# A change to a kernel

A Trainium2 kernel in raw Bass. Each change is traced through the code before it is run; then its result is given, and at the end why.

## The inputs

From the reference program:

~~~python
D_MODEL = 2048
BATCH = 1
SEQ = 256
DEPTH = 1
N_META = 16
BLOCK_Q = 128
D_MIX = D_MODEL
D_ATTN = D_MIX // 2
D_CONV = D_MIX - D_ATTN
ATTN_HEAD_DIM = 128
N_ATTN_HEADS = D_ATTN // ATTN_HEAD_DIM
CONV_GROUP_DIM = 128
N_CONV_GROUPS = D_CONV // CONV_GROUP_DIM
GROUP_DIM = 128
N_GROUPS = D_MIX // GROUP_DIM
CONV_WIDTH = 3
D_FF = -(-8 * D_MODEL // (3 * 256)) * 256
D_IN = 3 * D_ATTN + 3 * D_CONV + N_ATTN_HEADS
EPS = 1e-6
NEG = -1e30
HEAD_DIM = 128
ATTN_WIDTH = D_MODEL // 2
ATTN_HEADS = ATTN_WIDTH // HEAD_DIM
POOL_WIDTH = D_MODEL // 2
POOL_WINDOWS = (2, 4, 8, 16)
POOL_GROUPS = len(POOL_WINDOWS)
POOL_GROUP_WIDTH = POOL_WIDTH // POOL_GROUPS
DILATED_PATTERNS = ((128, 1), (512, 4), (2048, 16))
SUB_BLOCK = 128
D_FF_2 = 4 * D_MODEL
ROPE_THETA = 10000.0
LN_EPS = 1e-5
DEEPNORM_ALPHA = (2.0 * DEPTH) ** 0.25
DEEPNORM_BETA = (8.0 * DEPTH) ** -0.25
IN_WIDTH = 3 * ATTN_WIDTH + POOL_WIDTH + 2 * D_MODEL
_drawn_inputs = setup_inputs
def setup_inputs(seed=0):
    out = dict(first_inputs(seed))
    for name, value in second_inputs(seed + 1).items():
        if name != "x":
            out[name + "_2"] = value
    return out
def setup_inputs(seed=0):
    import zlib
    import numpy as np
    out = dict(_drawn_inputs(seed))
    spreads = {}
    factors = {'out_gain': 3.715,
     'norm_ffn': 5.068,
     'final_norm': 2.877,
     'pool_scale_2': 4.137,
     'ln_mix_b_2': 2.691,
     'ln_ff_b_2': 2.769}
    for name, (base, spread) in spreads.items():
        noise = np.random.default_rng([zlib.crc32(name.encode()), seed]).standard_normal(out[name].shape)
        drawn = base * np.exp(spread * noise) if base else spread * noise
        out[name] = __import__('jax').numpy.asarray(drawn.astype(out[name].dtype))
    for name, factor in factors.items():
        out[name] = (out[name] * factor).astype(out[name].dtype)
    return out
~~~

## The kernel

This version passes the check below. Parts that the changes do not touch are left out, as marked.

~~~python
from contextlib import ExitStack
import numpy as np
import concourse.bass as bass
from concourse import mybir
F32 = mybir.dt.float32
F32R = mybir.dt.float32r
I32 = mybir.dt.int32
ALU = mybir.AluOpType
ACT = mybir.ActivationFunctionType
AX_X = mybir.AxisListType.X
P = 128
D = 2048
KT = D // P
SEQ = 256
META = 16
TOK = META + SEQ
HEADS = 8
D_FF1 = 5632
D_FF2 = 8192
NEG = -1e30
RMS_EPS = 1e-6
LN_EPS = 1e-5
ALPHA = 2.0 ** 0.25
SCALE = float(P) ** -0.5
UNIT_K = 2
# ... lines 26 to 32 stand in the diff
GROUPS1 = (12, 12, 12, 8)
GROUPS2 = (16, 16, 16, 16)
KEYS1 = (META + P, TOK)
KEYS2 = (P, SEQ)
PARAMS = {}
_at = 0
for _name, _n in (("norm_mix", KT), ("out_gain", KT), ("norm_ffn", KT), ("final_norm", KT),
                  ("conv_w", 24), ("pool_scale", 8), ("ln_mix_g", KT), ("ln_mix_b", KT),
                  ("ln_ff_g", KT), ("ln_ff_b", KT), ("b_f", 1)):
# ... lines 42 to 44 left out
C_IDENT, C_FREQ, C_SIGN, C_RAMP = 0, P, P + 1, P + 2
# ... lines 46 to 49 left out
class Engine:
    def __init__(self, sem):
        self.sem, self.count, self.steps = sem, 0, []
    def do(self, make, *waits):
        self.count += 1
        self.steps.append((waits, make, self.sem, 1))
        return Ticket(self.sem, self.count)
    def quiet(self, make, *waits):
        self.steps.append((waits, make, None, 0))
    def load(self, make, sem, value, *waits):
        self.steps.append((waits, make, sem, 16))
        return Ticket(sem, value)
    def wait(self, *waits):
        self.steps.append((waits, None, None, 0))
    def now(self):
        return Ticket(self.sem, self.count)
    def play(self, eng):
        reached = {}
        for waits, make, sem, by in self.steps:
            for t in waits:
                if t is not None and t.value > reached.get(id(t.sem), 0):
# ... lines 71 to 78 left out
        self.ap, self.free, self.held, self.age = ap, (), False, 0
    def release(self, *tickets):
        self.free, self.held = tickets, False
class Ring:
    def __init__(self, aps):
        self.slots, self.turn = [Slot(a) for a in aps], 0
    def lend(self, aps, *free):
        lent = [Slot(a) for a in aps]
        for s in lent:
            s.free = free
        self.slots += lent
        return lent
    def take_back(self, lent):
        assert not any(s.held for s in lent)
        self.slots = [s for s in self.slots if s not in lent]
        return [t for s in lent for t in s.free]
    def take(self):
        free = [s for s in self.slots if not s.held]
        assert free, "no slot is free"
        s = min(free, key=lambda x: x.age)
        self.turn += 1
        s.age, s.held = self.turn, True
        return s
def two_blocks(nc, w, tokens, params, consts, mask1, mask2, positions, out):
    with ExitStack() as ctx:
# ... lines 104 to 107 left out
        h = sb("h", [P, KT, TOK])
        a_op = sb("a_op", [P, KT, 2, TOK], F32R)
        b_op = sb("b_op", [P, KT, 2, SEQ], F32R)
# ... lines 111 to 113 left out
        q = sb("q", [P, HEADS, SEQ])
        k = sb("k", [P, HEADS, TOK])
        v = sb("v", [P, 3, HEADS * P])
        ytile = sb("ytile", [P, KT, SEQ])
        probs = sb("probs", [P, 2, SEQ + TOK])
        probs_t = sb("probs_t", [P, 2 * SEQ])
        probs_t2 = sb("probs_t2", [META, P])
# ... lines 121 to 124 left out
        row = sb("row", [P, TOK])
# ... lines 126 to 128 left out
        acc = sb("acc", [P, TOK])
        acc2 = sb("acc2", [P, SEQ])
        csum = turn_tab[0:HEADS, 0:TOK]
        cneg = masks[0:HEADS, sum(KEYS1):sum(KEYS1) + TOK]
        cq = sb("cq", [P, 2, HEADS])
        gms = sb("gms", [P, KT, 2])
        work = Ring([sb(f"work{i}", [P, TOK])[:, :] for i in range(8)])
        tiny = Ring([sb(f"tiny{i}", [P, 6, 16])[:, :, :] for i in range(4)])
# ... lines 137 to 144 stand in the diff
        s_h = [sem(f"tokens_landed{i}") for i in range(KT // 2)]
        s_par, s_con, s_mask = sem("params_landed"), sem("consts_landed"), sem("masks_landed")
        s_pos, s_out = sem("positions_landed"), sem("outputs_stored")
        ident = con[:, C_IDENT:C_IDENT + P]
        def p_col(name, i):
            c = PARAMS[name] + i
            return par[:, c:c + 1]
        clock, asked = [0], [0]
        later_work = []
        def later(n, fn):
            asked[0] += 1
            later_work.append((clock[0] + n, asked[0], fn))
# ... lines 157 to 162 left out
        def staged(steps, gap=1):
            if next(steps, None) is not None:
                later(gap, lambda: staged(steps, gap))
        def need(book, key):
            while book.get(key) is None:
# ... lines 168 to 179 left out
        stream("w_in", KT, [0])
        order.extend(("w_f", 0, u, True) for u in range(2))
        stream("w_in", KT, range(1, 12))
        stream("w_out", KT, range(4))
        base = 0
        for n in GROUPS1:
            stream("w_gu", KT, range(base // 2, (base + n) // 2))
# ... lines 187 to 189 left out
        stream("w_in_2", KT, range(10))
        order.extend(("w_pool", 0, u, False) for u in range(2))
        stream("w_in_2", KT, range(10, 12))
# ... lines 193 to 195 left out
        stream("w_in_2", KT, range(12, 16))
# ... lines 197 to 199 left out
        stream("w_out_2", KT, range(4))
        base = 0
        for n in GROUPS2:
            stream("w_ff1", KT, range(base // 4, (base + n) // 4))
# ... lines 204 to 211 left out
        after = dict(zip(split_of, split_of[SPLIT - 1:]))
        loaded, landed, hi_done, lo_done = 0, {}, {}, {}
# ... lines 214 to 222 left out
        def raw_done(n, *readers):
            raw_free[n % RAW] = readers
            raw_read.add(n)
            load_units()
        def split_hi(n):
            if n is not None and n not in hi_done:
                i, j = n % RAW, place[n]
                hi_done[n] = act.do(lambda e: e.copy(w_hi[:, j, :], raw[:, i, :]), landed[n], *split_free[j])
        def split_lo(n):
            if n is not None and n not in lo_done:
                split_hi(n)
                i, j = n % RAW, place[n]
                lo_done[n] = dve.do(lambda e: e.tensor_tensor(
                    w_lo[:, j, :], raw[:, i, :], w_hi[:, j, :].bitcast(F32), ALU.subtract), hi_done[n])
                raw_done(n, hi_done[n], lo_done[n])
        unit_at = [0]
        def product(n_units, kt_of, moving, ready, tiles, width=P * BLOCK):
            per_unit = UNIT // width
            n_tiles = width // P
            banks = [None] * n_tiles
            for n in range(n_units):
                unit = unit_at[0]
                split_lo(unit)
                ahead = after.get(unit)
                j, last = place[unit], n == n_units - 1
                for t in range(n_tiles):
# ... lines 249 to 252 left out
                    cols, finish = tiles[t]
                    n_col = cols.stop - cols.start
                    if n == 0:
                        banks[t] = out_banks.take()
                    bank = banks[t]
                    for i in range(per_unit):
                        start, stop = n == 0 and i == 0, last and i == per_unit - 1
                        kt = kt_of(n, i)
# ... lines 261 to 267 stand in the diff
                                mm.reverse()
                        else:
                            mm = [(bank.ap[:, 0:n_col], wh, a_hi), (bank.ap[:, 0:n_col], wh, a_lo),
                                  (bank.ap[:, 0:n_col], wl, a_hi)]
                        for x, (o, s, m) in enumerate(mm):
                            tail = x == len(mm) - 1
                            def make(e, o=o, s=s, m=m, a=start and x == 0, z=stop and tail):
                                return e.matmul(o, s, m, start=a, stop=z, skip_group_check=True)
                            if tail and (stop or (t == n_tiles - 1 and i == per_unit - 1)):
                                done = pe.do(make, *waits)
                            else:
                                pe.quiet(make, *waits)
                    if last:
                        staged(finish(bank, done))
# ... lines 282 to 284 left out
        def from_a(kt, cols):
            return (a_op[:, kt, 0, cols], a_op[:, kt, 1, cols], a_op[:, kt, :, cols])
        def from_b(kt, cols):
            return (b_op[:, kt, 0, :], b_op[:, kt, 1, :], b_op[:, kt, :, :])
        REAL, ALL, CONV = slice(META, TOK), slice(0, TOK), slice(META - 2, TOK)
        def joined(bank, done):
            s = work.take()
            y = s.ap[:, 0:SEQ]
            t = act.do(lambda e: e.copy(y, bank.ap[:, SEQ:2 * SEQ]), done, *s.free)
            t = dve.do(lambda e: e.tensor_tensor(y, y, bank.ap[:, 0:SEQ], ALU.add), t)
            bank.release(t)
            return s, y, t
        def split_to(dst_hi, dst_lo, src, scale, *waits):
            if scale is None:
                t = act.do(lambda e: e.copy(dst_hi, src), *waits)
                return dve.do(lambda e: e.tensor_tensor(dst_lo, src, dst_hi.bitcast(F32), ALU.subtract), t)
            t = act.do(lambda e: e.activation(dst_hi, src, ACT.Copy, scale=scale), *waits)
            return dve.do(lambda e: e.scalar_tensor_tensor(
                dst_lo, src, scale, dst_hi.bitcast(F32), ALU.mult, ALU.subtract), t)
        def sums_to_rows(bank, col, src, starts, *waits):
            for n, s in enumerate(starts):
                t = pe.do(lambda e, n=n, s=s: e.matmul(bank.ap[:, col + n:col + n + 1], src[:, s:s + P],
                                                       ones[:, 0:1], start=True, stop=True),
                          *waits, *bank.free)
            return t
        def rsqrt(ms, y, scratch, *waits):
            t = dve.do(lambda e: e.reciprocal(scratch, ms), *waits)
            t = act.do(lambda e: e.activation(y, scratch, ACT.Sqrt), t)
            t = dve.do(lambda e: e.tensor_tensor(scratch, y, y, ALU.mult), t)
            t = dve.do(lambda e: e.tensor_tensor(scratch, scratch, ms, ALU.mult), t)
            t = dve.do(lambda e: e.tensor_scalar(scratch, scratch, -0.5, 1.5, ALU.mult, ALU.add), t)
            return dve.do(lambda e: e.tensor_tensor(y, y, scratch, ALU.mult), t)
        def rows_to_bank(bank, cols, starts, at, *waits):
            for col, s in zip(cols, starts):
                d = work.take()
                dg = d.ap[:, 0:P]
                t = dve.do(lambda e, col=col, dg=dg: e.tensor_scalar(dg, ident, col, None, ALU.mult),
                           *waits, *d.free)
                t = pe.do(lambda e, dg=dg, s=s: e.matmul(bank.ap[:, at + s:at + s + P], ones[:, :], dg,
# ... lines 324 to 330 stand in the diff
            ms, y, z = ty.ap[:, 0, 0:n], ty.ap[:, 1, 0:n], ty.ap[:, 2, 0:n]
            t = dve.do(lambda e: e.tensor_scalar(ms, bank.ap[:, 0:n], 1.0 / D, RMS_EPS, ALU.mult, ALU.add),
# ... lines 333 to 345 stand in the diff
            if first:
                acc_ready[0] = act.do(lambda e: e.activation(dst, src, ACT.Square), *waits, pe.now(), pool.now())
                return
            s = work.take()
            t = act.do(lambda e: e.activation(s.ap[:, 0:n], src, ACT.Square), *waits, *s.free)
            acc_ready[0] = pool.do(lambda e: e.tensor_tensor(dst, dst, s.ap[:, 0:n], ALU.add),
                                   t, acc_ready[0])
            s.release(acc_ready[0])
        got_h = []
        def load_h(i):
            got_h.append(sp.load(lambda e: e.dma_start(h[:, 2 * i:2 * i + 2, :], tokens[:, 2 * i:2 * i + 2, :]),
# ... lines 357 to 365 left out
        for i in range(3, KT // 2):
            load_h(i)
        got_con = sp.load(lambda e: e.dma_start(con[:, :], consts), s_con, 16)
        got_mask = sp.load(lambda e: e.dma_start(masks[:, 0:sum(KEYS1)], mask1), s_mask, 16)
        made_ones = pool.do(lambda e: e.memset(ones[:, :], 1.0))
        cleared = pool.do(lambda e: e.memset(probs[:, :, :], 0.0))
        a_ready = {}
        def first_operand(kt):
            a_ready[kt] = split_to(a_op[:, kt, 0, :], a_op[:, kt, 1, :], h[:, kt, :], p_col("norm_mix", kt),
                                   got_h[kt // 2], got_par)
        def first_square(kt):
            add_square(h[:, kt, :], kt == 0, acc[:, :], got_h[kt // 2])
        split_lo(0)
        first_operand(0)
        first_operand(1)
        split_lo(1)
        first_operand(2)
        first_operand(3)
        split_lo(2)
        for kt in range(4, KT):
# ... lines 386 to 395 stand in the diff
            def finish(bank, done):
                while row_ready[0] is None:
                    step()
                k_ready[hd] = dve.do(lambda e: e.tensor_tensor(k[:, hd, :], bank.ap[:, 0:TOK], row[:, :], ALU.mult),
                                     done, row_ready[0])
                bank.release(k_ready[hd])
                yield
            return ALL, finish
        def finish_q(hd):
            def finish(bank, done):
                s, y, t = joined(bank, done)
                yield True
                q_ready[hd] = dve.do(lambda e: e.scalar_tensor_tensor(
                    q[:, hd, :], y, SCALE, row[:, REAL], ALU.mult, ALU.mult), t, row_ready[0])
                s.release(q_ready[hd])
            return REAL, finish
        def to_v(hd, src_slot, src, t, n_full, rest):
            bank = side_banks.take()
            for n in range(n_full):
                t2 = pe.do(lambda e, n=n: e.transpose(bank.ap[:, n * P:(n + 1) * P], src[:, n * P:(n + 1) * P], ident),
                           t, got_con, *bank.free)
            if rest:
                t2 = pe.do(lambda e: e.transpose(bank.ap[0:rest, n_full * P:(n_full + 1) * P],
                                                 src[:, n_full * P:n_full * P + rest], ident))
            src_slot.release(t2)
            f = act.do(lambda e: e.copy(v[:, 0:n_full, hd * P:(hd + 1) * P],
                                        bank.ap[:, 0:n_full * P].rearrange("p (n d) -> p n d", d=P)), t2)
            if rest:
                f = act.do(lambda e: e.copy(v[0:rest, n_full, hd * P:(hd + 1) * P],
                                            bank.ap[0:rest, n_full * P:(n_full + 1) * P]), t2)
            bank.release(f)
            v_ready[hd] = f
        def finish_v(hd):
            def finish(bank, done):
                s = work.take()
                t = dve.do(lambda e: e.tensor_tensor(s.ap, bank.ap[:, 0:TOK], row[:, :], ALU.mult),
                           done, row_ready[0], *s.free)
# ... lines 433 to 435 left out
                to_v(hd, s, s.ap, t, 2, META)
            return ALL, finish
        c_ready = [None]
        H8 = slice(0, HEADS)
        def finish_f(bank, done):
            s1, s2, s3 = work.take(), work.take(), work.take()
            z, e1, m = s1.ap[H8, :], s2.ap[H8, :], s3.ap[H8, :]
            bf = par[H8, PARAMS["b_f"]:PARAMS["b_f"] + 1]
            t = dve.do(lambda e: e.tensor_tensor(z, bank.ap[H8, 0:TOK], row[H8, :], ALU.mult),
                       done, row_ready[0], *s1.free)
            bank.release(t)
            t = dve.do(lambda e: e.tensor_scalar(z, z, bf, None, ALU.add), t)
# ... lines 448 to 452 left out
            t2 = dve.do(lambda e: e.memset(m, 1.0), *s3.free)
            t = dve.do(lambda e: e.tensor_tensor_scan(csum, m, z, 0.0, ALU.mult, ALU.add), t, t2)
# ... lines 455 to 458 left out
            def turn():
# ... lines 460 to 471 left out
        product(2, lambda n, i: 8 * n + i, from_a, a_of, [(ALL, finish_f)], width=P)
# ... lines 473 to 478 left out
        def softmax(slot, spans, t, counts, *more):
            ty = tiny.take()
            mx, l, r = ty.ap[:, 0, 0:2], ty.ap[:, 1, 0:2], ty.ap[:, 2, 0:2]
            for i, (a, n) in enumerate(spans):
                t = dve.do(lambda e, i=i, a=a, n=n: e.reduce_max(mx[:, i:i + 1], slot.ap[:, a:a + n], AX_X), t, *ty.free)
# ... lines 484 to 498 left out
            ty.release(t)
            return t
        y_ready, ms_ready = {}, {}
        def group_square(g):
            s = work.take()
            y = s.ap[:, 0:SEQ]
            t = act.do(lambda e: e.activation(y, ytile[:, g, :], ACT.Square), y_ready[g], *s.free)
            def sums():
                b = side_banks.take()
                t2 = sums_to_rows(b, 0, s.ap, (0, P), t)
                s.release(t2)
                ms_ready[g] = dve.do(lambda e: e.tensor_scalar(gms[:, g, :], b.ap[:, 0:2], 1.0 / P, RMS_EPS,
                                                               ALU.mult, ALU.add), t2)
                b.release(ms_ready[g])
            later(3, sums)
        probs_t_free = [()]
        q_cols = (0, KEYS1[0])
        def head1(hd):
            state = {}
            def scores():
                b, s = side_banks.take(), prob_ring.take()
                sel = con[H8, hd:hd + 1].to_broadcast([HEADS, P])
                for i in range(2):
                    n, o = KEYS1[i], q_cols[i]
                    pe.quiet(lambda e, i=i, n=n, o=o: e.matmul(
                        b.ap[:, o:o + n], q[:, hd, i * P:(i + 1) * P], k[:, hd, 0:n], start=True, stop=False),
                        q_ready[hd], k_ready[hd], *b.free)
                    t = pe.do(lambda e, n=n, o=o: e.matmul(b.ap[:, o:o + n], sel, cneg[:, 0:n],
                                                           start=False, stop=True), c_ready[0])
                spans = ((0, KEYS1[0]), (SEQ, KEYS1[1]))
                for i, (a, n) in enumerate(spans):
                    o = q_cols[i]
                    t = dve.do(lambda e, i=i, a=a, n=n, o=o: e.scalar_tensor_tensor(
                        s.ap[:, a:a + n], b.ap[:, o:o + n], cq[:, i, hd:hd + 1], masks[:, o:o + n],
                        ALU.add, ALU.add), t, c_ready[0], got_mask, cleared, *s.free)
                b.release(t)
# ... lines 535 to 559 stand in the diff
                                             stop=True, skip_group_check=True))
                probs_t_free[0] = (t,)
                y_ready[hd] = act.do(lambda e: e.copy(ytile[:, hd, :], bo.ap[:, 0:SEQ]), t)
# ... lines 563 to 570 stand in the diff
            n = 2 * len(groups)
            ms = gms[:, groups[0]:groups[-1] + 1, :].rearrange("p g i -> p (g i)")
            y, z = ty.ap[:, 1, 0:n], ty.ap[:, 2, 0:n]
            t = rsqrt(ms, y, z, *[ms_ready[g] for g in groups], *ty.free)
            def one(x, g):
                b = side_banks.take()
                t2 = rows_to_bank(b, [ty.ap[:, 1, 2 * x + i:2 * x + i + 1] for i in range(2)], (0, P), 0, t)
                if x == len(groups) - 1:
                    ty.release(dve.now())
                later(1, lambda: scaled_group(g, b, t2))
            def scaled_group(g, b, t2):
                s = work.take()
                yn = s.ap[:, 0:SEQ]
                t3 = dve.do(lambda e: e.tensor_tensor(yn, ytile[:, g, :], b.ap[:, 0:SEQ], ALU.mult), t2, *s.free)
                b.release(t3)
                b_ready[g] = split_to(b_op[:, g, 0, :], b_op[:, g, 1, :], yn, p_col("out_gain", g), t3, *waits)
                s.release(b_ready[g])
            for x, g in enumerate(groups):
# ... lines 589 to 595 stand in the diff
                s = work.take()
                y = s.ap[:, 0:CONV_TOK]
                t = dve.do(lambda e: e.tensor_tensor(y, bank.ap[:, 0:CONV_TOK], row[:, CONV], ALU.mult), done, *s.free)
                bank.release(t)
                if what == "gate_c":
                    conv["gc", j] = (s, y, t)
                    return
                yield True
# ... lines 604 to 608 left out
                o = work.take()
                u = o.ap[:, 0:SEQ]
                t = dve.do(lambda e: e.tensor_scalar(u, y[:, 0:SEQ], p_col("conv_w", j), None, ALU.mult), t, *o.free)
                for tap in (1, 2):
                    t = dve.do(lambda e, tap=tap: e.scalar_tensor_tensor(
                        u, y[:, tap:tap + SEQ], p_col("conv_w", 8 * tap + j), u, ALU.mult, ALU.add), t)
                s.release(t)
                conv["u", j] = (o, u, t)
            def finish_b(bank, done):
                s, y, t = joined(bank, done)
                yield True
                t = pool.do(lambda e: e.tensor_tensor(y, y, row[:, REAL], ALU.mult), t)
# ... lines 621 to 624 left out
                g = HEADS + j
# ... lines 626 to 629 left out
                if j in (3, 7):
                    later(5, lambda: normed_groups(list(range(g - 3, g + 1))))
# ... lines 632 to 636 left out
        def into_h(j, bank, done, first_scale=None):
            hr = h[:, j, REAL]
            old = (h_ready[j],) if j in h_ready else ()
            if first_scale is None:
                t = dve.do(lambda e: e.tensor_tensor(hr, hr, bank.ap[:, 0:SEQ], ALU.add), done, *old)
            else:
                t = dve.do(lambda e: e.scalar_tensor_tensor(hr, hr, first_scale, bank.ap[:, 0:SEQ],
                                                            ALU.mult, ALU.add), done, *old)
            t = dve.do(lambda e: e.tensor_tensor(hr, hr, bank.ap[:, SEQ:2 * SEQ], ALU.add), t)
            bank.release(t)
            h_ready[j] = t
            return t
        def finish_norm_tile(j, gain, waits_a):
            def run(bank, done):
                t = into_h(j, bank, done)
                yield True
                a_ready[j] = split_to(a_op[:, j, 0, REAL], a_op[:, j, 1, REAL], h[:, j, REAL],
                                      p_col(gain, j), t, waits_a)
# ... lines 655 to 678 stand in the diff
            a_ready[kt] = None
        row_ready[0] = None
        for b in range(4):
            product(U, kt_plain, from_b, b_of, [finish_norm_tile(4 * b + i, "norm_ffn", a_free) for i in range(4)])
        def finish_gate_up(slot, what, keep, b_free):
            def finish(bank, done):
                s, y, t = joined(bank, done)
                yield True
                while row_ready[0] is None:
                    step()
                t = dve.do(lambda e: e.tensor_tensor(y, y, row[:, REAL], ALU.mult), t, row_ready[0])
# ... lines 690 to 702 left out
        def angles():
            s1, s2, s3 = work.take(), work.take(), work.take()
            ang, n, r = (s.ap[:, 0:SEQ] for s in (s1, s2, s3))
            freq, sign = con[:, C_FREQ:C_FREQ + 1], con[:, C_SIGN:C_SIGN + 1]
            got = sp.load(lambda e: e.dma_start(n.bitcast(I32), positions), s_pos, 16, *s2.free)
            for _ in range(12):
                yield True
            t = dve.do(lambda e: e.tensor_copy(ang, n.bitcast(I32)), got, *s1.free)
# ... lines 711 to 717 left out
            for c in (part1, part2, part3):
                t = dve.do(lambda e, c=c: e.scalar_tensor_tensor(ang, n, -c, ang, ALU.mult, ALU.add), t)
# ... lines 720 to 722 left out
            ts = act.do(lambda e: e.activation(sinr, ang, ACT.Sin), t, pe.now())
# ... lines 724 to 726 left out
            t = dve.do(lambda e: e.tensor_scalar(ang, ang, -1.0, float(np.pi / 2), ALU.mult, ALU.add), t)
# ... lines 728 to 733 left out
        later(40, lambda: staged(angles()))
        def scaled_angles():
            while row_ready[0] is None:
                step()
            t1, t2 = turned["angles"]
            dve.do(lambda e: e.tensor_tensor(cosr, cosr, row[:, REAL], ALU.mult), t1, t2, row_ready[0])
            return dve.do(lambda e: e.tensor_tensor(sinr, sinr, row[:, REAL], ALU.mult))
        keep = {}
        base = 0
        for gi, n in enumerate(GROUPS1):
# ... lines 744 to 751 left out
            def finish_down(j):
                def add(bank, done):
# ... lines 754 to 766 left out
        def finish_rope(dst, hd, book):
            def finish(bank, done):
# ... lines 769 to 775 left out
                t2 = act.do(lambda e: e.copy(w_[64:128, :], y[0:64, :]))
                yield True
                t3 = dve.do(lambda e: e.tensor_tensor(y, y, cosr, ALU.mult), t2, rope_ready[0])
                t2 = pool.do(lambda e: e.tensor_tensor(w_, w_, sinr, ALU.mult), t2, rope_ready[0])
# ... lines 780 to 784 left out
        def finish_v2(hd):
            def finish(bank, done):
                s, y, t = joined(bank, done)
                yield True
                t = dve.do(lambda e: e.tensor_tensor(y, y, row[:, REAL], ALU.mult), t, row_ready[0])
# ... lines 790 to 797 left out
        def residual(j):
            t = dve.do(lambda e: e.scalar_tensor_tensor(h[:, j, REAL], h[:, j, REAL], p_col("final_norm", j),
                                                        row[:, REAL], ALU.mult, ALU.mult),
                       row_ready[0], h_ready[j], a_ready[j], act.now())
            h_ready[j] = t
        for j in range(KT):
            later(1 + 2 * j, lambda j=j: residual(j))
# ... lines 805 to 807 left out
        def head2(hd):
            state = {}
            cols = (0, KEYS2[0])
            spans = ((0, KEYS2[0]), (KEYS2[0], KEYS2[1]))
            def scores():
                b, s = side_banks.take(), prob_ring.take()
# ... lines 814 to 818 left out
                t = dve.do(lambda e: e.scalar_tensor_tensor(s.ap[:, 0:P + SEQ], b.ap[:, 0:P + SEQ], SCALE,
                                                            masks[:, 0:P + SEQ], ALU.mult, ALU.add),
# ... lines 821 to 823 left out
                state.update(s=s, t=softmax(s, spans, t, counts))
            def turn():
                s, t = state["s"], state["t"]
                bt = side_banks.take()
                for x, a in enumerate((0, P, 2 * P)):
                    t2 = pe.do(lambda e, a=a: e.transpose(bt.ap[:, a:a + P], s.ap[:, a:a + P], ident), t, *bt.free)
                s.release(t2)
                f = act.do(lambda e: e.copy(probs_t[:, 0:3 * P], bt.ap[:, 0:3 * P]), t2, *probs_t_free[0])
                bt.release(f)
                state["t"] = f
            def values():
                bo = side_banks.take()
                hs = slice(hd * P, (hd + 1) * P)
                pe.quiet(lambda e: e.matmul(bo.ap[:, 0:SEQ], v[:, 0, hs], probs_t[:, 0:SEQ], start=True, stop=False,
                                            skip_group_check=True), state["t"], v_ready[hd], *bo.free)
                t = pe.do(lambda e: e.matmul(bo.ap[:, P:SEQ], v[:, 1, hs], probs_t[:, SEQ:3 * P], start=False,
                                             stop=True, skip_group_check=True))
                probs_t_free[0] = (t,)
                s = work.take()
                y = s.ap[:, 0:SEQ]
                f = act.do(lambda e: e.copy(y, bo.ap[:, 0:SEQ]), t, *s.free)
                bo.release(f)
# ... lines 846 to 853 stand in the diff
        pool_ready = {}
        def finish_u(j):
            g = j // 2
            win = POOL_WINDOWS[g]
            def finish(bank, done):
                s, y, t = joined(bank, done)
                yield True
                x = work.take()
                tz = pool.do(lambda e: e.memset(x.ap[:, 0:META], 0.0), *x.free)
                t = dve.do(lambda e: e.tensor_tensor(x.ap[:, REAL], y, row[:, REAL], ALU.mult), t, *x.free)
                s.release(t)
                src, lo, span, t = x, 0, 1, (t, tz)
                while span < win:
                    lo += span
                    o = work.take()
                    t = (pool.do(lambda e, o=o, src=src, lo=lo, span=span: e.tensor_tensor(
                        o.ap[:, lo:TOK], src.ap[:, lo:TOK], src.ap[:, lo - span:TOK - span], ALU.add), *t, *o.free),)
# ... lines 871 to 875 left out
                dst = ytile[:, 8 + j, :]
                ramp = con[:, C_RAMP + 16 * g:C_RAMP + 16 * (g + 1)]
                t1 = dve.do(lambda e: e.scalar_tensor_tensor(dst, src.ap[:, REAL], 1.0 / win, x.ap[:, REAL],
                                                             ALU.mult, ALU.subtract), *t)
                t2 = dve.do(lambda e: e.tensor_tensor(src.ap[:, META:2 * META], src.ap[:, META:2 * META], ramp, ALU.mult), t1)
                pool_ready[j] = dve.do(lambda e: e.tensor_tensor(dst[:, 0:META], src.ap[:, META:2 * META],
                                                                 x.ap[:, META:2 * META], ALU.subtract), t2)
# ... lines 883 to 888 left out
        def finish_gate(slot, *waits):
            def finish(bank, done):
                s, y, t = joined(bank, done)
                yield True
                t = dve.do(lambda e: e.tensor_tensor(y, y, row[:, REAL], ALU.mult), t)
                yield True
                sig_ready[slot] = act.do(lambda e: e.activation(ytile[:, slot, :], y, ACT.Sigmoid), t, *waits)
# ... lines 896 to 901 left out
        for half in range(2):
            n = n0 + half
            for g in (2 * half, 2 * half + 1):
                for m in range(2):
                    bank = out_banks.take()
                    for kt in range(2):
                        at = (g % 2) * 512 + kt * 256 + m * P
                        t = pe.do(lambda e, n=n, at=at, g=g, kt=kt, bank=bank: e.matmul(
                            bank.ap[:, 0:SEQ], raw[:, n % RAW, at:at + P], ytile[:, 8 + 2 * g + kt, :],
                            start=(kt == 0), stop=(kt == 1)), landed[n], pool_ready[2 * g + kt], *bank.free)
                    j = 2 * g + m
                    s = work.take()
                    y = s.ap[:, 0:SEQ]
                    f = act.do(lambda e, y=y, bank=bank: e.copy(y, bank.ap[:, 0:SEQ]), t, *s.free)
# ... lines 916 to 926 left out
        def branches(b, base, to_a):
# ... lines 928 to 935 left out
            def pooled_(i):
                j = 4 * b + i
                def finish(bank, done):
# ... lines 939 to 943 left out
                    if to_a is None:
                        merged_ready[j] = pool.do(lambda e: e.tensor_tensor(q[:, j, :], y, ytile[:, base + i, :], ALU.add),
# ... lines 946 to 948 left out
                    t = pool.do(lambda e: e.tensor_tensor(y, y, ytile[:, base + i, :], ALU.add), t, sig_ready[base + i])
# ... lines 950 to 959 left out
        for x in range(4):
            base = (0, 4, 8, 12)[x]
            product(U, kt_plain, from_a, a_of, [finish_gate(base + i, pool.now(), dve.now()) for i in range(4)])
        a_free = pe.now()
        flush()
        for j in range(KT):
# ... lines 966 to 968 left out
        for j in range(8):
            later(1 + j, lambda j=j: late_split(j))
# ... lines 971 to 973 left out
        HALF = KT // 2
        shift_ready = [None]
        sum_ready = [None, None]
        def centre(j, first):
            hr = h[:, j, REAL]
            t = dve.do(lambda e: e.tensor_tensor(hr, hr, shift[:, :], ALU.subtract), h_ready[j], shift_ready[0],
                       pool.now())
            h_ready[j] = t
            if first:
                sum_ready[0] = dve.do(lambda e: e.tensor_copy(acc[:, REAL], hr), t, pool.now(), pe.now())
                sum_ready[1] = act.do(lambda e: e.activation(acc2[:, :], hr, ACT.Square), t, pe.now(), pool.now())
                return
            s = work.take()
            t2 = act.do(lambda e: e.activation(s.ap[:, 0:SEQ], hr, ACT.Square), t, *s.free)
            adder = dve if j == KT - 1 else pool
            sum_ready[0] = adder.do(lambda e: e.tensor_tensor(acc[:, REAL], acc[:, REAL], hr, ALU.add), t, sum_ready[0])
            sum_ready[1] = adder.do(lambda e: e.tensor_tensor(acc2[:, :], acc2[:, :], s.ap[:, 0:SEQ], ALU.add),
                                   t2, sum_ready[1])
            s.release(sum_ready[1])
        def norm_tile(j):
            if j < HALF:
                hr = h[:, j, REAL]
                if j == 0:
                    sum_ready[0] = dve.do(lambda e: e.tensor_copy(acc[:, REAL], hr), h_ready[j], pool.now(), pe.now())
                else:
                    sum_ready[0] = pool.do(lambda e: e.tensor_tensor(acc[:, REAL], acc[:, REAL], hr, ALU.add),
                                           h_ready[j], sum_ready[0])
                if j == HALF - 1:
                    def mean():
                        b = side_banks.take()
                        t = pe.do(lambda e: e.matmul(b.ap[:, 0:SEQ], ones[:, :], acc[:, REAL], start=True, stop=True),
                                  sum_ready[0], *b.free)
# ... lines 1006 to 1019 stand in the diff
            means = ty.ap[:, 5, 0:4]
            warm = act.do(lambda e: e.activation(ty.ap[:, 1, 0:1], ones[:, 0:1], ACT.Sqrt), *ty.free)
            t = sums_to_rows(bank, 0, acc, (META, META + P), sum_ready[0])
            t = sums_to_rows(bank, 2, acc2, (0, P), sum_ready[1])
            t = dve.do(lambda e: e.tensor_scalar(means, bank.ap[:, 0:4], 1.0 / D, None, ALU.mult), t, *ty.free)
            bank.release(t)
            d = means[:, 0:2]
            t = dve.do(lambda e: e.tensor_tensor(z, d, d, ALU.mult), t)
            t = dve.do(lambda e: e.scalar_tensor_tensor(m2, means[:, 2:4], LN_EPS, z, ALU.add, ALU.subtract), t)
            t = rsqrt(m2, y, z, t, warm)
            t = dve.do(lambda e: e.scalar_tensor_tensor(o, d, -1.0, y, ALU.mult, ALU.mult), t)
            rows = side_banks.take()
            rows_to_bank(rows, [ty.ap[:, 1, i:i + 1] for i in range(2)], (0, P), 0, t)
            t = rows_to_bank(rows, [ty.ap[:, 3, i:i + 1] for i in range(2)], (0, P), SEQ, t)
            ty.release(dve.now())
            return rows, t
        def normed_tile(j, gain, bias, rows, ready):
            hr = h[:, j, REAL]
            t = dve.do(lambda e: e.tensor_tensor(hr, hr, rows.ap[:, 0:SEQ], ALU.mult), h_ready[j], ready, *sum_ready)
            t = dve.do(lambda e: e.tensor_tensor(hr, hr, rows.ap[:, SEQ:2 * SEQ], ALU.add), t)
            h_ready[j] = act.do(lambda e: e.activation(hr, hr, ACT.Identity, scale=p_col(gain, j), bias=p_col(bias, j)), t)
            if j == KT - 1:
                rows.release(t)
# ... lines 1043 to 1051 left out
        a_free = pe.now()
        flush()
        rows, ready = norm_rows()
        for j in range(KT):
            a_ready[j] = None
        def normed_pair(j):
            his = []
            for x in (j, j + 1):
                t = normed_tile(x, "ln_mix_g", "ln_mix_b", rows, ready)
                his.append(act.do(lambda e, x=x: e.copy(a_op[:, x, 0, REAL], h[:, x, REAL]), t, a_free))
# ... lines 1062 to 1066 left out
        for j in range(4, KT, 2):
            later(2 * j - 6, lambda j=j: normed_pair(j))
# ... lines 1069 to 1096 left out
        rows, ready = norm_rows()
# ... lines 1098 to 1112 left out
def pack_weight(m, tiles=None):
    rows, cols = m.shape
# ... lines 1115 to 1122 left out
def shape_constants():
# ... lines 1124 to 1131 left out
    rows = np.arange(P)[:, None]
# ... lines 1133 to 1142 left out
def kernel(**inputs):
# ... lines 1144 to 1203 left out
    got = r.results[0]["out"]
    return np.ascontiguousarray(got.transpose(2, 1, 0)).reshape(1, SEQ, D)
~~~

## The check

Each version is built for the chip and then run in the instruction-level simulator with its race detector on. The run must end, and the outputs must be finite and agree with the reference within bounds. A version can fail by a data race, a semaphore race, a deadlock, NaN or inf, wrong values, a read of memory that it has not written, or a refusal by the build. The simulator fills memory that was never written with NaN and refuses most reads of bytes that still belong to an earlier tile.

## Change 1, to the kernel above

~~~diff
--- before.py
+++ after.py
@@ -26,7 +26,7 @@
 BLOCK = 4
 UNIT = UNIT_K * BLOCK * P
 RAW = 5
-HEAD_STEPS = 14
+HEAD_STEPS = 16
 SPLIT = 4
 CONV_TOK = SEQ + 2
 POOL_WINDOWS = (2, 4, 8, 16)
@@ -137,8 +137,8 @@
         prob_ring = Ring([probs[:, i, :] for i in range(2)])
         def psum(name):
             return ctx.enter_context(nc.psum_tensor(name, [P, 512], F32))
-        out_banks = Ring([psum(f"out_bank{i}")[:, :] for i in range(5)])
-        side_banks = Ring([psum(f"side_bank{i}")[:, :] for i in range(3)])
+        out_banks = Ring([psum(f"out_bank{i}")[:, :] for i in range(6)])
+        side_banks = Ring([psum(f"side_bank{i}")[:, :] for i in range(2)])
         sp = Engine(None)
         pe, act, dve, pool = (Engine(sem(f"{n}_done")) for n in ("pe", "act", "dve", "pool"))
         s_raw = [sem(f"raw_landed{i}") for i in range(RAW)]
@@ -261,7 +261,7 @@
                         a_hi, a_lo, a_both = moving(kt, cols)
                         at = i * width + t * P
                         wh, wl = w_hi[:, j, at:at + P], w_lo[:, j, at:at + P]
-                        waits = [hi_done[unit], lo_done[unit], *ready(kt)] + (list(bank.free) if start else [])
+                        waits = [lo_done[unit], *ready(kt)] + (list(bank.free) if start else [])
                         if n_col == SEQ:
                             mm = [(bank.ap[:, 0:2 * SEQ], wh, a_both), (bank.ap[:, 0:SEQ], wl, a_hi)]
                             if not start:
@@ -324,7 +324,8 @@
                                                          start=True, stop=True), t, *bank.free)
                 d.release(t)
             return t
-        def rms_rows(dst, starts, *waits):
+        row_ready = [None]
+        def rms_rows(at, starts, *waits):
             bank, ty = side_banks.take(), tiny.take()
             n = len(starts)
             t = sums_to_rows(bank, 0, acc, starts, *waits)
@@ -333,13 +334,13 @@
                        t, *ty.free)
             bank.release(t)
             t = rsqrt(ms, y, z, t)
-            b2 = side_banks.take()
-            t = rows_to_bank(b2, [ty.ap[:, 1, i:i + 1] for i in range(n)], starts, 0, t)
+            yield True
+            spread = side_banks.take()
+            t = rows_to_bank(spread, [ty.ap[:, 1, i:i + 1] for i in range(n)], [s - at for s in starts], 0, t)
             ty.release(dve.now())
-            width = starts[-1] + P
-            t = act.do(lambda e: e.copy(dst[:, 0:width], b2.ap[:, 0:width]), t, dve.now(), pool.now())
-            b2.release(t)
-            return t
+            row_ready[0] = act.do(lambda e: e.copy(row[:, at:TOK], spread.ap[:, 0:TOK - at]),
+                                  t, dve.now(), pool.now())
+            spread.release(row_ready[0])
         acc_ready = [None]
         def add_square(src, first, dst, *waits):
             n = src.shape[-1]
@@ -386,10 +387,7 @@
             later(2 * kt - 7, lambda kt=kt: first_operand(kt))
         for kt in range(KT):
             later(2 * kt, lambda kt=kt: first_square(kt))
-        row_ready = [None]
-        def first_row():
-            row_ready[0] = rms_rows(row, (0, P, TOK - P), acc_ready[0], made_ones, got_con)
-        later(2 * KT + 1, first_row)
+        later(2 * KT + 3, lambda: staged(rms_rows(0, (0, P, TOK - P), acc_ready[0], made_ones, got_con), 6))
         a_of = lambda kt: need(a_ready, kt)
         q_ready, k_ready, v_ready = {}, {}, {}
         def finish_k(hd):
@@ -535,25 +533,28 @@
                 state.update(s=s, t=softmax(s, spans, t, None))
             def turn():
                 s, t = state["s"], state["t"]
-                bt, bo = side_banks.take(), side_banks.take()
+                got = []
                 for kt in range(2):
+                    b = side_banks.take()
                     for i in range(2):
-                        o = kt * SEQ + i * P
-                        pe.quiet(lambda e, i=i, kt=kt, o=o: e.transpose(
-                            bt.ap[:, o:o + P], s.ap[:, i * SEQ + kt * P:i * SEQ + (kt + 1) * P], ident),
-                            t, *bt.free)
-                t2 = pe.do(lambda e: e.transpose(bo.ap[0:META, SEQ:SEQ + P], s.ap[:, 2 * SEQ:2 * SEQ + META], ident),
-                           *bo.free)
+                        t2 = pe.do(lambda e, i=i, kt=kt, b=b: e.transpose(
+                            b.ap[:, i * P:(i + 1) * P], s.ap[:, i * SEQ + kt * P:i * SEQ + (kt + 1) * P], ident),
+                            t, *b.free)
+                    if kt == 0:
+                        t2 = pe.do(lambda e, b=b: e.transpose(b.ap[0:META, SEQ:SEQ + P],
+                                                              s.ap[:, 2 * SEQ:2 * SEQ + META], ident))
+                        got.append(act.do(lambda e, b=b: e.copy(probs_t2[:, :], b.ap[0:META, SEQ:SEQ + P]),
+                                          t2, *probs_t_free[0]))
+                    got.append(act.do(lambda e, b=b, kt=kt: e.copy(probs_t[:, kt * SEQ:(kt + 1) * SEQ],
+                                                                   b.ap[:, 0:SEQ]), t2, *probs_t_free[0]))
+                    b.release(*got)
                 s.release(t2)
-                f = act.do(lambda e: e.copy(probs_t[:, :], bt.ap[:, :]), t2, *probs_t_free[0])
-                g = dve.do(lambda e: e.tensor_copy(probs_t2[:, :], bo.ap[0:META, SEQ:SEQ + P]), t2, *probs_t_free[0])
-                bt.release(f)
-                state.update(bo=bo, t=(f, g))
+                state["t"] = got
             def values():
-                bo = state["bo"]
+                bo = side_banks.take()
                 hs = slice(hd * P, (hd + 1) * P)
                 pe.quiet(lambda e: e.matmul(bo.ap[:, 0:SEQ], v[:, 0, hs], probs_t[:, 0:SEQ], start=True, stop=False,
-                                            skip_group_check=True), *state["t"], v_ready[hd])
+                                            skip_group_check=True), *state["t"], v_ready[hd], *bo.free)
                 pe.quiet(lambda e: e.matmul(bo.ap[:, P:SEQ], v[0:META, 2, hs], probs_t2[:, :], start=False,
                                             stop=False, skip_group_check=True))
                 t = pe.do(lambda e: e.matmul(bo.ap[:, 0:SEQ], v[:, 1, hs], probs_t[:, SEQ:2 * SEQ], start=False,
@@ -563,8 +564,8 @@
                 bo.release(y_ready[hd])
                 group_square(hd)
             later(HEAD_STEPS * hd + 1, scores)
-            later(HEAD_STEPS * hd + 12, turn)
-            later(HEAD_STEPS * hd + 18, values)
+            later(HEAD_STEPS * hd + 15, turn)
+            later(HEAD_STEPS * hd + 24, values)
         b_ready = {}
         def normed_groups(groups, *waits):
             ty = tiny.take()
@@ -589,7 +590,7 @@
                 later(3 + 2 * x, lambda x=x, g=g: one(x, g))
         for hd in range(HEADS):
             head1(hd)
-        later(HEAD_STEPS * HEADS + 20, lambda: normed_groups(list(range(HEADS))))
+        later(HEAD_STEPS * HEADS + 22, lambda: normed_groups(list(range(HEADS))))
         conv = {}
         def finish_conv(j, what):
             def finish_edge(bank, done):
@@ -655,24 +656,8 @@
                 yield True
                 add_square(h[:, j, REAL], j == 0, acc[:, REAL], t)
                 if j == KT - 1:
-                    def rows():
-                        row_ready[0] = rms_rows_real(acc_ready[0])
-                    later(2, rows)
+                    later(10, lambda: staged(rms_rows(META, (META, META + P), acc_ready[0]), 8))
             return REAL, run
-        def rms_rows_real(*waits):
-            bank, ty = side_banks.take(), tiny.take()
-            t = sums_to_rows(bank, 0, acc, (META, META + P), *waits)
-            ms, y, z = ty.ap[:, 0, 0:2], ty.ap[:, 1, 0:2], ty.ap[:, 2, 0:2]
-            t = dve.do(lambda e: e.tensor_scalar(ms, bank.ap[:, 0:2], 1.0 / D, RMS_EPS, ALU.mult, ALU.add),
-                       t, *ty.free)
-            bank.release(t)
-            t = rsqrt(ms, y, z, t)
-            b2 = side_banks.take()
-            t = rows_to_bank(b2, [ty.ap[:, 1, i:i + 1] for i in range(2)], (0, P), 0, t)
-            ty.release(dve.now())
-            t = act.do(lambda e: e.copy(row[:, REAL], b2.ap[:, 0:SEQ]), t, dve.now(), pool.now())
-            b2.release(t)
-            return t
         b_of = lambda kt: need(b_ready, kt)
         a_free = pe.now()
         for kt in range(KT):
@@ -846,8 +831,8 @@
                 b_ready[hd] = split_to(b_op[:, hd, 0, :], b_op[:, hd, 1, :], y, None, f, b_free)
                 s.release(b_ready[hd])
             later(HEAD_STEPS * hd + 1, scores)
-            later(HEAD_STEPS * hd + 12, turn)
-            later(HEAD_STEPS * hd + 18, values)
+            later(HEAD_STEPS * hd + 15, turn)
+            later(HEAD_STEPS * hd + 24, values)
         b_free = pe.now()
         for hd in range(HEADS):
             head2(hd)
@@ -1006,14 +991,13 @@
                         shift_ready[0] = act.do(lambda e: e.activation(shift[:, :], b.ap[:, 0:SEQ], ACT.Copy,
                                                                        scale=1.0 / (HALF * P)), t, dve.now(), pool.now())
                         b.release(shift_ready[0])
-                        centre(0, True)
-                    later(2, mean)
+                    later(10, mean)
+                    for x in range(HALF):
+                        later(15 + 2 * x, lambda x=x: centre(x, x == 0))
                 return
             while shift_ready[0] is None:
                 step()
             centre(j, False)
-            for x in {8: (1, 2), 9: (3, 4), 10: (5, 6), 11: (7,)}.get(j, ()):
-                centre(x, False)
         def norm_rows():
             bank, ty = side_banks.take(), tiny.take()
             d, y, z, o, m2 = (ty.ap[:, i, 0:2] for i in (0, 1, 2, 3, 4))
~~~

### Trace

1. The hunks, in order.
 - `HEAD_STEPS` 14 to 16: spacing of head steps on the build clock.
 - PSUM rings: `out_banks` 5 to 6, `side_banks` 3 to 2.
 - `product`: `hi_done[unit]` leaves the PE wait list.
 - `rms_rows` becomes a generator with offset `at`. It sets `row_ready[0]`, and `b2` is renamed `spread`.
 - `first_row` becomes a staged call at `2 * KT + 3`, gap 6.
 - `head1.turn`: one bank per `kt`, three ACT copies, no DVE copy. `values` takes its own bank.
 - Offsets: turn +15, values +24 (both heads), `normed_groups` +22.
 - `rms_rows_real` removed. `finish_norm_tile` stages `rms_rows(META, ...)` at 10, gap 8.
 - `norm_tile`: mean at 10, centres 0..7 at 15 + 2x. The `{8: (1, 2), ...}` table goes.

2. PSUM space: each tensor is `[P, 512]` F32, 2 KiB per partition, one bank. 6 + 2 = 8 banks, and the Trainium skill gives 8 of 2 KiB. It fits exactly, as 5 + 3 did.

3. Does PE still wait for `w_hi`? `lo_done[n] = dve.do(... ALU.subtract), hi_done[n])` makes the DVE subtraction wait on the ACT copy and read its output. PE waits for that subtraction's own increment, so the chain ACT write, DVE wait, DVE increment, PE wait orders `w_hi` before the matmul. `split_lo(unit)` runs before the tile loop, so the key exists. The removed wait was redundant.

4. Can two side banks run out (`assert free, "no slot is free"`, a build-time stop)? Takers that release within one call: `scores`, `turn` (in `head1` each `kt`), `values`, `sums`, `to_v`, `mean`, and both halves of `rms_rows` (`bank.release(t)` comes before the `yield`). Takers that hold across steps: `one` (taken at clock c, released by `scaled_group` at c + 1) and `rows` of `norm_rows`.
 - `one` for x and x+1 are two steps apart, so a single `normed_groups` holds one bank at most.
 - The head group's `one` calls run at 150 + 3 to 150 + 17. The last head `sums` is at 16·7 + 24 + 3 = 139, so no head step is left to be a third taker even if a conv group overlaps.
 - While heads run (clock 1 to 139), one conv `normed_groups` can hold one bank, and each head step takes one and releases it. Two suffice.
 - The two conv groups are started by j = 3 and j = 7, which are different conv tile batches; their overlap is unlikely.
 - `rows` is held until j = 15 through `later(2 * j - 6)`, 22 steps. `norm_rows` itself uses `bank`, releases it, then takes `rows`.
 No exhaustion is found in the printed lines.

5. `rms_rows`, first use: starts (0, 128, 144), `at` = 0. `sums_to_rows` fills bank columns 0..2 and DVE reads 3. After the yield, `spread` gets columns 0..127, 128..255 and 144..271. The overlap carries the same values. ACT copies `row[:, 0:272]` from `spread.ap[:, 0:272]`. Second use: `at` = 16, starts (16, 144) give offsets 0 and 128, and `row[:, 16:272]` comes from 256 columns. Both match the old copies. Each lambda binds locals that are assigned once (`bank`, `spread`, `at`).

6. Does anyone meet `row_ready[0]` as `None`? `play` skips `None` tickets, so an unguarded reader would not wait for the new row. First block: `row_ready` is set at 35 + 6 = 41, and the last `first_square` is at 30, before the lambda reads `acc_ready[0]`. `finish_k` has `while row_ready[0] is None: step()`. The stream order puts `w_in` block 0 ahead of `w_f`, and `finish_f` reads the row unguarded. If that block is the k block, the guard runs first; the intervening lines that call `product` are left out. Second use: row after 10 + 8 steps, and `finish_gate_up` and `scaled_angles` loop on it.

7. `residual` reads `row_ready[0]` unguarded at `later(1 + 2 * j)`. The old row was itself computed by `later(2, rows)`, so residual 0 at 1 could not immediately follow the final norm. `finish_rope` stands between, and its wait on `rope_ready` leads to the looping `scaled_angles`. The product calls are left out, so this rests on the printed order of definitions. The old row is protected by `dve.now(), pool.now()`, evaluated when the copy is queued.

8. `turn`, by hand. kt 0: transposes of `s` columns 0:128 and 256:384 to bank columns 0:128 and 128:256, and meta 512:528 to `b.ap[0:META, 256:384]`. The last transpose follows on the in-order PE queue after the waits on `t` and `b.free`. ACT waits on `t2`, the newest of the three, then copies to `probs_t2` and `probs_t[:, 0:256]`. kt 1: columns 128:256 and 384:512 to the other bank, then `probs_t[:, 256:512]`. For row block 0 the unused columns past 144 hold the `cleared` zeros. This is the old layout `o = kt * SEQ + i * P`. ACT may read PSUM, and the output is SBUF. `s.release(t2)` comes after the last transpose.

9. Reuse between heads: `turn` of head hd at 16hd + 15, `values` at +24, next `scores` at +17, next `turn` at +31. `probs_t_free[0]` is set by `values` before the next `turn`, and every ACT copy waits on it. `values` waits on all three `got` tickets and now on `*bo.free`, so a bank still read by ACT or DVE is not overwritten; that covers the collision between a PE write and a reader that the Trainium skill warns of under PSUM bank collisions. In `values`, `start=True` comes first over 0:256 and the others accumulate. Correct.

10. `normed_groups(range(8))` needs `ms_ready` for all eight: the last at 139, the call at 150. Closed. Consumers of `b_ready` go through `need`; whether head 2 clears old entries is left out.

11. `norm_tile`: can `centre(8, False)` precede `centre(0, True)`? If so, its sum would be overwritten by the copy into `acc`, and `acc2` would be stale. With T the clock of tile 7, mean is at T + 10 and `centre(0)` at T + 15. The next block has 8 units of 4 tiles (KT 16, `UNIT_K` 2). `later(2 * kt - 7, ...)`, two steps per kt, implies one clock step per tile. Tile 8 then finishes about 7·4 + 1 = 29 steps later. 15 < 29, so the initialiser comes first. The `while shift_ready[0] is None` guard alone would not prove it, but the spacing does. Centre 7 at T + 29 may swap with centre 8, and sums commute through the `sum_ready` chain.

12. Does `centre(0)` overwrite `acc` while mean's matmul reads it? It waits on `pe.now()`, taken after mean was queued, and on `shift_ready[0]`. All centres are queued well before tile 15 and the `flush()` ahead of `norm_rows`. Closed.

13. Deadlock: every ticket waited on exists when the step is appended, so waits point backwards in one global order. No cycle can form.

14. Weighing: the riskiest new access is the delayed `centre(0, True)` initialisation of `acc` and `acc2`, closed by `later(15 + 2 * x, ...)` against a 29-step block gap. Next is the two-bank side ring, closed by the immediate releases. The remaining doubt lies in left-out lines: callers of the removed helper, `step`, and the resets of books. No fault is found, so a pass is forecast.

Verdict before the run: it passes the check (chance of passing: 80 in 100).

### Result

The version passed the check.

## Why change 1 passed

A near version failed with a data race:

~~~text
PsumBankConflict: PSUM bank conflict (core 0): Activation READ(side_bank0) and the earlier DVE READ(side_bank0) both use PSUM bank 6, partitions 0-31, and nothing orders them: the earlier instruction is DVE instruction #130 and engine Activation is only synchronized with DVE instructions through #126.
Prior Instruction I-22355 : DVE TensorCopy wait:S[pe_done]>=108 out=[dt.float32@probs_t2_set:[[128, 16], [1, 128]]] in=[dt.float32@side_bank0_set+256:[[512, 16], [1, 128]]]  update:S[dve_done]++1
Current Instruction I-18169 : ACT TensorCopy wait:S[pe_done]>=108 out=[dt.float32@probs_t_set:[[512, 128], [1, 256]]] in=[dt.float32@side_bank0_set:[[512, 128], [1, 256]]]  update:S[act_done]++1
~~~

From that version to this one:

~~~diff
--- before.py
+++ after.py
@@ -544,5 +544,5 @@
                         t2 = pe.do(lambda e, b=b: e.transpose(b.ap[0:META, SEQ:SEQ + P],
                                                               s.ap[:, 2 * SEQ:2 * SEQ + META], ident))
-                        got.append(dve.do(lambda e, b=b: e.tensor_copy(probs_t2[:, :], b.ap[0:META, SEQ:SEQ + P]),
+                        got.append(act.do(lambda e, b=b: e.copy(probs_t2[:, :], b.ap[0:META, SEQ:SEQ + P]),
                                           t2, *probs_t_free[0]))
                     got.append(act.do(lambda e, b=b, kt=kt: e.copy(probs_t[:, kt * SEQ:(kt + 1) * SEQ],
~~~

The easiest place to break is the new `turn`. At kt == 0 one side bank holds both the two probability transposes (columns 0:256) and the meta transpose `b.ap[0:META, SEQ:SEQ + P]`, and two copies read that bank after the same `t2`. Both are `act.do`, so they run in turn on one engine.

The near version differs only in `dve.do(... tensor_copy(probs_t2 ...` for the first copy. Its message names the pair: DVE #130 reading `side_bank0` at +256 and ACT reading it from 0, both waiting only for `pe_done` >= 108, with ACT synchronized with DVE only through #126. The columns are disjoint, yet the reads share PSUM bank 6, partitions 0-31.

The rule comes from the message, and the Trainium skill's PSUM page agrees: two engines on one bank and quadrant at once collide, reads against reads included, and it reports error 1004 with mostly wrong data for the colliding readers, measured on trn2. The near version on a chip: not run.

The starting kernel also used DVE for `probs_t2`, but it read `bo` while ACT read `bt`, two separate banks. Merging them into `b` removed that protection; moving the copy to ACT replaces it.

The trace in hindsight. The forecast was right, but no step tested the place the near version broke. Step 8 listed the ACT copies without saying why both must be on one engine, and step 9 applied the bank rule only to "a PE write and a reader".

Step 12 is false: "All centres are queued well before tile 15". `norm_tile` calls `centre(j, False)` for j = 8 to 15 at their own tiles, so centre 15 is queued at tile 15; only centres 0 to 7 are delayed.

Steps 6 and 7 rested on left-out product calls. Step 11 guessed one clock step per tile, as `step` is not printed, and step 4 called overlap of the conv groups "unlikely". The pass settles for the simulator that no assertion fired and that the row and centre order held.

To carry over. When a change puts two results into one PSUM bank, check that all readers of that bank and quadrant are on one engine or ordered by a wait, even if they only read and their columns are disjoint.
